# A change to a kernel

A Trainium2 kernel in raw Bass. Each change is traced through the code before it is run; then its result is given, and at the end why.

## The inputs

From the reference program:

~~~python
D_MODEL = 1024
BATCH = 1
SEQ = 512
DEPTH = 1
HEAD_DIM = 64
A_HEADS = 8
A_WIDTH = A_HEADS * HEAD_DIM
DECAY_LORA = 64
ICLR_LORA = 64
GATE_LORA = 160
GN_EPS = 64e-5
B_HEADS = 8
B_WIDTH = B_HEADS * HEAD_DIM
MOBA_BLOCK = 256
MOBA_TOP_K = 3
MOBA_Q_CHUNK = 16
FFN_HIDDEN = ((8 * D_MODEL // 3 + 255) // 256) * 256
RMS_EPS = 1e-6
SHIFT_WIDTH = 3 * A_WIDTH + DECAY_LORA + ICLR_LORA + GATE_LORA
PROJ_WIDTH = SHIFT_WIDTH + 3 * B_WIDTH + 2 * D_MODEL
kernel_name = "hybrid_rwkv7_moba_gated_block"
_drawn_inputs = setup_inputs
def setup_inputs(seed: int = 0) -> dict:
    key = jax.random.key(seed)
    ks = jax.random.split(key, 22)
    L = DEPTH
    f32 = jnp.float32
    def nrm(k, shape, scale):
        return jax.random.normal(k, shape, f32) * scale
    return {
        "x": nrm(ks[0], (BATCH, SEQ, D_MODEL), 1.0),
        "norm_mix_g": 1.0 + nrm(ks[1], (L, D_MODEL), 0.02),
        "w_in": nrm(ks[2], (L, D_MODEL, PROJ_WIDTH), D_MODEL ** -0.5),
        "mu_shift": jax.random.uniform(ks[3], (L, SHIFT_WIDTH), f32),
        "w0": jax.random.uniform(ks[4], (L, A_WIDTH), f32, -6.0, 0.0),
        "w_decay_up": nrm(ks[5], (L, DECAY_LORA, A_WIDTH), 0.5 * DECAY_LORA ** -0.5),
        "a0": nrm(ks[6], (L, A_WIDTH), 0.5),
        "w_iclr_up": nrm(ks[7], (L, ICLR_LORA, A_WIDTH), ICLR_LORA ** -0.5),
        "w_gate_up": nrm(ks[8], (L, GATE_LORA, A_WIDTH), GATE_LORA ** -0.5),
        "k_k": 0.85 + nrm(ks[9], (L, A_WIDTH), 0.05),
        "k_a": 1.0 + nrm(ks[10], (L, A_WIDTH), 0.05),
        "r_k": nrm(ks[11], (L, A_HEADS, HEAD_DIM), 0.1),
        "ln_x_w": 1.0 + nrm(ks[12], (L, A_WIDTH), 0.02),
        "ln_x_b": nrm(ks[13], (L, A_WIDTH), 0.02),
        "w_up_a": nrm(ks[14], (L, A_WIDTH, D_MODEL), A_WIDTH ** -0.5),
        "w_up_b": nrm(ks[15], (L, B_WIDTH, D_MODEL), B_WIDTH ** -0.5),
        "w_o": nrm(ks[16], (L, D_MODEL, D_MODEL), D_MODEL ** -0.5),
        "norm_ffn_g": 1.0 + nrm(ks[17], (L, D_MODEL), 0.02),
        "w_ffn_in": nrm(ks[18], (L, D_MODEL, 2 * FFN_HIDDEN), D_MODEL ** -0.5),
        "w_ffn_out": nrm(ks[19], (L, FFN_HIDDEN, D_MODEL), FFN_HIDDEN ** -0.5),
        "norm_final_g": 1.0 + nrm(ks[20], (D_MODEL,), 0.02),
    }
def setup_inputs(seed=0):
    import zlib
    import numpy as np
    out = dict(_drawn_inputs(seed))
    spreads = {}
    factors = {'norm_mix_g': 3.801,
     'w_decay_up': 7.212,
     'k_k': 27.079,
     'k_a': 3.041,
     'ln_x_w': 61.998,
     'ln_x_b': 59.278,
     'norm_ffn_g': 11.659,
     'norm_final_g': 8.763}
    for name, (base, spread) in spreads.items():
        noise = np.random.default_rng([zlib.crc32(name.encode()), seed]).standard_normal(out[name].shape)
        drawn = base * np.exp(spread * noise) if base else spread * noise
        out[name] = __import__('jax').numpy.asarray(drawn.astype(out[name].dtype))
    for name, factor in factors.items():
        out[name] = (out[name] * factor).astype(out[name].dtype)
    return out
~~~

## The kernel

This version passes the check below. Parts that the changes do not touch are left out, as marked.

~~~python
from contextlib import ExitStack
import concourse.bass as bass
from concourse import mybir
F32 = mybir.dt.float32
F32R = mybir.dt.float32r
U32 = mybir.dt.uint32
ALU = mybir.AluOpType
ACT = mybir.ActivationFunctionType
AX = mybir.AxisListType
P = 128
D = 1024
T = 512
KD = D // P
TT = T // P
HD = 64
AW = 512
NP_ = AW // P
NH = AW // HD
# ... lines 19 to 61 left out
def build(nc, x, norm_mix_g, w_in, mu_shift, w0, w_decay_up, a0, w_iclr_up, w_gate_up, k_k, k_a, r_k,
# ... lines 63 to 67 left out
    with ExitStack() as ctx:
        at = [(nc.sbuf_base + 31) // 32 * 32]
# ... lines 70 to 79 left out
        PS = ctx.enter_context(nc.psum_tensor("PS", [P, 8, 512], F32))
# ... lines 81 to 91 left out
        at[0] = (at[0] + ROW - 1) // ROW * ROW
# ... lines 93 to 102 left out
        at[0] = base
        lmix = sb("lmix", [P, 3, 512])
        assert at[0] <= mixers
        at[0] = base
        stage = sb("stage", [P, 2, NP_, T])
        at[0] = mixers
# ... lines 109 to 113 left out
        at[0] = mixers
        MT_rb = sb("MT_rb", [P, NH, 2, P])
        LK_rk = sb("LK_rk", [P, NH, 2, P])
        v_at = at[0]
        at[0] = mixers
# ... lines 119 to 124 left out
        at[0] = gate_at
# ... lines 126 to 132 left out
        at[0] = lora_at
        V_tok = sb("V_tok", [P, AW])
# ... lines 135 to 138 left out
        kkE_R = sb("kkE_R", [P, NP_, TT, 2, P])
# ... lines 140 to 149 left out
        at[0] = base
        sq = sb("sq", [P, NP_, T])
        kk = sb("kk", [P, NP_, T])
        at[0] = scratch
        sg = sb("sg", [P, NP_, T])
        X = sb("X", [P, NP_, T])
        at[0] = scratch
        Mfull = sb("Mfull", [P, NP_, 2, TT, P])
        inverse_at = at[0]
        at[0] = scratch
        Tc = sb("Tc", [P, NP_, 2, TT, QB])
        TTc = sb("TTc", [P, NP_, 2, TT, QB])
        U_sb = sb("U_sb", [P, NH, HD])
        TmT = sb("TmT", [P, NH, P])
        S_sb = sb("S_sb", [P, NP_, HD])
        S_tmp = sb("S_tmp", [P, NP_, HD])
        assert at[0] <= inverse_at
        at[0] = inverse_at
# ... lines 168 to 170 left out
        at[0] = inverse_at
        PR = sb("PR", [P, 2, 4, P])
        G_sb = PR[:, 0].rearrange("p h (two d) -> p (h two) d", two=2)
# ... lines 174 to 181 left out
        at[0] = top
        V_b = sb("V_b", [P, TT, AW])
        at[0] = top
        aT = sb("aT", [P, NP_, T])
        at[0] = mixers
# ... lines 187 to 194 left out
        at[0] = B_tok_at
        alibi = sb("alibi", [P, 2, T])
        assert at[0] <= kkE_at
        at[0] = kkE_at
# ... lines 199 to 202 left out
        at[0] = mixed
# ... lines 204 to 208 left out
        at[0] = base
# ... lines 210 to 216 left out
        at[0] = mix_end
        gates = sb("gates", [P, KD, 2, T])
        assert at[0] <= top
        at[0] = base
        xn2 = sb("xn2", [P, TT, D])
        junk2 = sb("junk2", [P, D])
        at[0] = base
# ... lines 224 to 364 left out
        def cols(bank, shape, **k):
            return PS[:, bank, :].rearrange(shape, **k)
# ... lines 367 to 506 left out
        def _(pool):
# ... lines 508 to 546 left out
            def rows(p):
                if p == 0:
                    pool.wait_ge(gmid_ready, 1)
                pool.tensor_tensor(gg[:, p, 0:TT - 1], kkE_R[:, p, 0:TT - 1, 1, P - 1], gmid[:, p, 1:TT], ALU.mult)\
# ... lines 551 to 553 left out
                pool.tensor_tensor(kkE_R[:, p, :, 1, :], by_chunk(rkvT[:, p, :]), kkE_R[:, p, :, 1, :], ALU.mult)\
# ... lines 555 to 570 left out
            pool.memset(TmT[:], 0.0).then_inc(T_zeros, 1)
            pool.wait_ge(rk_ready, NP_)
            pool.memset(MT_rb[:, :, 1, :], 0.0)
            pool.memset(LK_rk[:], 0.0).then_inc(score_zeros, 1)
            def place_T(c):
# ... lines 576 to 584 left out
                for q in range(NQ):
# ... lines 586 to 589 left out
                    link(pool.tensor_copy(TmT[r, :, r].rearrange("i (b a) j -> i b a j", b=2),
# ... lines 591 to 639 left out
        def _(act):
# ... lines 641 to 705 left out
            def exps(p):
# ... lines 707 to 710 left out
                act.activation(kkE_R[:, p, :, 1, :], by_chunk(X[:, p, :]), ACT.Exp, scale=-CDEC)
                act.activation(Kt[:, p, :], X[:, p, :], ACT.Exp, scale=CDEC)
                act.activation(kkE_R[:, p, :, 0, :], by_chunk(sg[:, p, :]), ACT.Exp, scale=-CDEC).then_inc(E_ready, 1)
# ... lines 714 to 729 left out
            def tokens(c):
                for i, (dst, bank) in enumerate(((V_tok, 2), (B_tok, 3), (K_tok, 0))[0:3 if c < TT - 1 else 1]):
# ... lines 732 to 735 left out
                    act.activation(dst[:], PS[:, bank, :], ACT.Copy).then_inc(tok_ready, 1)
            def join_32(c, half):
# ... lines 738 to 742 left out
                act.activation(TmT[lo, :, hi], PS[lo, 6 + half, 256:512].rearrange("p (h c) -> p h c", c=QB),
                               ACT.Copy).then_inc(T_ready, 1)
            def join_64(c, half):
                act.wait_ge(zz_mm, 4 * c + 2 + half + 1)
                act.activation(TmT[0:HD, 4 * half:4 * half + 4, HD:P],
                               PS[0:HD, 6 + half, 0:256].rearrange("p (h d) -> p h d", d=HD), ACT.Copy)\
                   .then_inc(T_ready, 1)
            def minus_u(c):
                for half in range(2):
# ... lines 752 to 755 left out
                    act.activation(U_sb[:, 4 * half:4 * half + 4, :],
# ... lines 757 to 915 left out
        def _(dve):
# ... lines 917 to 992 left out
            def key_rows(p):
                dve.wait_ge(kk_ready, p + 1)
                dve.wait_ge(E_ready, p + 1)
                e = kkE_R[:, p, :, 0, :]
# ... lines 997 to 1017 left out
            def scores(c):
                if c == 0:
                    dve.wait_ge(score_zeros, 1)
                for q in range(8):
# ... lines 1022 to 1025 left out
                    dst = (MT_rb if q < 4 else LK_rk)[:, h:h + 2]
# ... lines 1027 to 1040 left out
            def state_g(c):
                for half in range(2):
                    dve.wait_ge(g_mm, 2 * c + half + 1)
                    dve.tensor_copy(G_sb[:, 4 * half:4 * half + 4, :],
# ... lines 1045 to 1048 left out
            def state(c):
# ... lines 1050 to 1052 left out
                if c:
                    link(dve.tensor_tensor(S_tmp[:], src, S_sb[:], ALU.add))
                    dve.wait_ge(y_mm, c + 1)
                    dve.tensor_tensor(S_sb[:], S_tmp[:], wide(gg[:, :, c], HD), ALU.mult).then_inc(S_ready, 1)
                else:
                    dve.tensor_tensor(S_sb[:], src, wide(gg[:, :, c], HD), ALU.mult).then_inc(S_ready, 1)
# ... lines 1059 to 1252 left out
        def _(pe):
            def three(out_, a_hi, a_lo, b_hi, b_lo, start, stop):
                pe.matmul(out_, a_hi, b_hi, start=start, stop=False)
                pe.matmul(out_, a_hi, b_lo, start=False, stop=False)
                return pe.matmul(out_, a_lo, b_hi, start=False, stop=stop)
            def project(u, fourth, bank, width=P, act_=(hT_hi, hT_lo), k0=0, nk=KD, fresh=None):
                q = fourth % NSPL
                for k in range(nk):
# ... lines 1261 to 1263 left out
                    ins = three(PS[0:width, bank, :], w_hi[:, q, w], w_lo[:, q, w], act_[0][:, k, :],
# ... lines 1265 to 1299 left out
            def key_products(p):
# ... lines 1301 to 1309 left out
                for c in range(TT):
                    for odd in range(2):
                        r = slice(HD * odd, HD * odd + HD)
                        ins = pe.matmul(PS[:, b + odd, c * P:(c + 1) * P], kkE_R[r, p, c, 0, :],
# ... lines 1314 to 1316 left out
            def scores(c):
# ... lines 1318 to 1329 left out
                for q in range(0, 8, 2):
                    bank_free(q)
                    bank_free(q + 1)
                    for i in range(2):
                        for odd in range(2):
                            r = slice(HD * odd, HD * odd + HD)
                            p = 2 * (q % 4 // 2) + i
                            ins = pe.matmul(PS[:, (q + odd) % 4, i * 2 * P:(i + 1) * 2 * P],
                                            (Bt if q < 4 else Kt)[r, p, cs],
                                            kkE_R[r, p, c, :, :].rearrange("p a b -> p (a b)"),
                                            start=True, stop=True)
                            if i == 1:
                                ins.then_inc(score_mm, 1)
                    if c:
                        fill(c, 0, 2 + q // 2, 1)
            def tokens(c):
                cs = slice(c * P, (c + 1) * P)
                for i, (bank, sd) in enumerate(((2, 7), (3, 8), (0, 5))[0:3 if c < TT - 1 else 1]):
                    pe.wait_ge(score_ready, 8 * c + sd)
                    for p in range(NP_):
                        src = (rkvT[:, 8 + p, cs], Bt[:, p, cs], Kt[:, p, cs])[i]
                        ins = pe.transpose(PS[:, bank, p * P:(p + 1) * P], src, ident[:])
                    ins.then_inc(tok_mm, 1)
            def products_32(c, half):
                lo, hi = slice(HD * half, HD * half + QB), slice(HD * half + QB, HD * half + HD)
                if half == 0:
                    pe.wait_ge(score_ready, 8 * c + 4)
                    if c == 0:
                        pe.wait_ge(t_loaded, 16 * NQ)
                        pe.wait_ge(TTc_ready, 1)
                        pe.wait_ge(vb_ready, TT)
                        pe.wait_ge(bonv_ready, NP_)
                    else:
                        pe.wait_ge(yc_ready, c)
                if c:
                    pe.wait_ge(G_ready, 2 * (c - 1) + half + 1)
                for h in range(NH):
                    ins = pe.matmul(PS[hi, 4 + half, QB * h:QB * h + QB], MT_rb[lo, h, 0, hi], Tc[lo, h % 4, h // 4, c, :],
                                    start=True, stop=True, tile_position=(HD * half, HD * half + QB))
                ins.then_inc(pr_mm, 1)
            def products_64(c, half):
                pe.wait_ge(T_ready, 4 * c + 2)
                for i in range(4):
                    h = 4 * half + i
                    ins = pe.matmul(PS[HD:P, 4 + half, i * HD:i * HD + HD], MT_rb[0:HD, h, 0, HD:P], Tm[0:HD, h, :],
                                    start=True, stop=True)
                ins.then_inc(pr_mm, 1)
            def merge_32(c, half):
                lo, hi = slice(HD * half, HD * half + QB), slice(HD * half + QB, HD * half + HD)
                pe.wait_ge(pr_ready, 4 * c + half + 1)
                if c:
                    pe.wait_ge(U_ready, 2 * (c - 1) + half + 1)
                else:
                    pe.wait_ge(m_odd_ready, NP_)
                if half:
                    pe.wait_ge(fill_ready, 2 * c + 1)
                for h in range(NH):
                    w = PR[hi, h // 4, h % 4, 0:QB]
                    tt = TTc[hi, h % 4, h // 4, c, :]
                    if half == 0:
                        pe.matmul(PS[hi, 6, QB * h:QB * h + QB], tt, w, start=True, stop=True,
                                  tile_position=(QB, QB))
                    ins = pe.matmul(PS[lo, 6 + half, 256 + QB * h:256 + QB * h + QB], w, tt,
                                    start=True, stop=True, tile_position=(HD * half + QB, HD * half))
                ins.then_inc(zz_mm, 1)
            def merge_64(c, half):
                pe.wait_ge(pr_ready, 4 * c + 2 + half + 1)
                pe.wait_ge(T_ready, 4 * c + 2)
                for i in range(4):
                    ins = pe.matmul(PS[0:HD, 6 + half, i * HD:(i + 1) * HD], PR[HD:P, half, i, 0:HD],
                                    TmT[HD:P, 4 * half + i, HD:P], start=True, stop=True)
                ins.then_inc(zz_mm, 1)
            def fill(c, i, k0, nk):
                u = U_QK + 2 * c + i
                q = u % NSPL
                for k in range(k0, k0 + nk):
                    if k == 0:
                        take(u)
                        if i == 0 and c == 0:
                            pe.wait_ge(vb_ready, 1)
                        if i and c < TT - 1:
                            pe.wait_ge(tok_ready, 3 * c + 2)
                        elif i:
                            pe.wait_ge(score_ready, 8 * c + 8)
                    w = slice(k * P, (k + 1) * P)
                    ins = three(PS[:, FILL_BANK[i], :], w_hi[:, q, w], w_lo[:, q, w], hT_hi[:, k, :], hT_lo[:, k, :], k == 0,
# ... lines 1416 to 1421 stand in the diff
                if c:
                    pe.wait_ge(S_ready, c)
                pe.wait_ge(pr_ready, 4 * (c + 1))
# ... lines 1425 to 1440 stand in the diff
                for half in range(2):
                    pe.wait_ge(G_ready, 2 * c + half + 1)
# ... lines 1443 to 1450 stand in the diff
                for h in range(NH):
                    r = slice(HD * (h % 2), HD * (h % 2) + HD)
                    hc = slice(h * HD, (h + 1) * HD)
                    o = PS[r, 0, (h // 2) * HD:(h // 2 + 1) * HD]
                    pe.matmul(o, K_tok[:, hc], V_tok[:, hc], start=True, stop=False)
                    ins = pe.matmul(o, B_tok[:, hc], U_sb[:, 4 * (h % 2) + h // 2, :], start=False, stop=True)
                ins.then_inc(s_mm, 1)
            def outputs(c):
                pe.wait_ge(U_ready, 2 * c + 2)
                pe.wait_ge(G_ready, 2 * c + 2)
                for odd, bank in ((0, 4), (1, 5)):
# ... lines 1462 to 1475 stand in the diff
                if c + 1 < TT:
                    pe.wait_ge(score_ready, 8 * (c + 1) + 8)
                for p in range(NP_):
                    ins = pe.transpose(PS[:, 1, p * P:(p + 1) * P],
                                       yT[:, p, :], ident[:])
                ins.then_inc(yT_mm, 1)
            for u in range(N_SHIFT):
                take(u)
                if u >= 3:
                    pe.wait_ge(mixed_ready, u - 1)
                project(u, u, shift_bank(u), GH if u in (U_LORA + 1, U_LORA + 2) else P, fresh=0 if u == 0 else None)\
                    .then_inc(w_used, 1)
                if u in (3, 4):
                    lora(2 * (u - 3))
                    lora(2 * (u - 3) + 1)
                if 4 <= u < 8:
                    key_norm(u - 4)
                if u in (9, 11):
                    key_products(u - 9)
                    key_products(u - 8)
            def gate_rows():
                for p in range(NP_):
                    if p == NP_ - 1:
                        pe.wait_ge(mixed_ready, N_SHIFT)
                    for k in range(2):
                        ins = pe.matmul(PS[:, 1 + p, :], wupg[:, k, p * P:(p + 1) * P], gdT[:, k, :],
                                        start=k == 0, stop=k == 1)
                ins.then_inc(gate_mm, 1)
            def bonus_rows(p):
                pe.wait_ge(rk_ready, p + 1)
                pe.wait_ge(gate_ready, p + 1)
                pe.matmul(PS[:, 1 + p, :], blk1[:], rk[:, p, :], start=True, stop=True).then_inc(bonus_mm, 1)
            for j in range(4):
                u = U_VB + j
                q = u % NSPL
                take(u)
                if j == 0:
                    pe.wait_ge(nrm2_ready, NP_)
                    pe.wait_ge(mixed_ready, N_SHIFT - 1)
                    pe.wait_ge(m_even_ready, NP_)
                    pe.wait_ge(m_odd_ready, NP_)
                for kk_ in range(2):
                    k = 2 * j + kk_
                    w = slice(512 * kk_, 512 * kk_ + 512)
                    for t in range(TT):
                        ts = slice(t * P, (t + 1) * P)
                        ins = three(PS[:, VB_BANK[t], :], hT_hi[:, k, ts], hT_lo[:, k, ts], w_hi[:, q, w], w_lo[:, q, w],
                                    k == 0, k == KD - 1)
                ins.then_inc(w_used, 1)
                if j == 0:
                    gate_rows()
                if j == 2:
                    for p in range(NP_):
                        bonus_rows(p)
            for c in range(TT):
                more = c + 1 < TT
                scores(c)
                tokens(c)
                fill(c, 0, 6, 2)
                if c:
                    y_T(c - 1)
                products_32(c, 0)
                fill(c, 1, 0, 1)
                products_32(c, 1)
                fill(c, 1, 1, 1)
                merge_32(c, 0)
                merge_32(c, 1)
                fill(c, 1, 2, 1)
                products_64(c, 0)
                products_64(c, 1)
                fill(c, 1, 3, 1)
                merge_64(c, 0)
                merge_64(c, 1)
                solve(c)
                fill(c, 1, 5, 2)
                if more:
                    state(c)
                fill(c, 1, 7, 1)
                outputs(c)
            def attn_scores(m):
# ... lines 1556 to 1703 left out
~~~

## The check

Each version is built for the chip and then run in the instruction-level simulator with its race detector on. The run must end, and the outputs must be finite and agree with the reference within bounds. A version can fail by a data race, a semaphore race, a deadlock, NaN or inf, wrong values, a read of memory that it has not written, or a refusal by the build. The simulator fills memory that was never written with NaN and refuses most reads of bytes that still belong to an earlier tile. The race detector takes semaphore waits and drains, with what follows from them, as order. Queue order serves between TensorE's matmuls and transposes, except in the row-tile case below; on another engine it does not order a compute instruction's write after an earlier compute instruction's read, whatever the distance. It also counts as data races, when nothing orders them, two engines on one PSUM bank and 32-partition quadrant, reads included; two matmuls from different row tiles of one tiling mode into one bank and quadrant; and two Pool instructions in which different Q7 cores both read or both write the same 16 partitions, the cores being counted from each operand's start partition. A wait on an engine's compute instruction covers its earlier compute instructions. Most reads of SBUF or PSUM bytes last written under another tensor's name are refused, padding included.

## Change 1, to the kernel above

~~~diff
--- before.py
+++ after.py
@@ -1416,6 +1416,12 @@
                                 k == KD - 1)
                 if k == KD - 1:
                     ins.then_inc(w_used, 1)
+            def halves(out_, lhs, rhs, start, stop):
+                pe.matmul(out_[0:HD], lhs[:, 0:HD], rhs, start=start, stop=stop)
+                return pe.matmul(out_[HD:P], lhs[:, HD:P], rhs, start=start, stop=stop)
+            def from_state(out_, lhs, rhs, stop):
+                pe.matmul(out_[0:HD], lhs[:, 0:HD], rhs, start=False, stop=stop)
+                return pe.matmul(out_[HD:P], lhs[:, HD:P], rhs, start=False, stop=stop)
             def solve(c):
                 pe.wait_ge(tok_ready, 3 * c + (3 if c < TT - 1 else 1))
                 pe.wait_ge(score_ready, 8 * c + 8)
@@ -1425,16 +1431,16 @@
                 for odd in range(2):
                     for i in range(4):
                         h = 2 * i + odd
-                        ins = pe.matmul(PS[:, 4 + odd, i * HD:(i + 1) * HD], LK_rk[:, 4 * odd + i, 0, :],
-                                        V_tok[:, h * HD:(h + 1) * HD], start=i == 0 or c == 0, stop=c == 0)
+                        ins = halves(PS[:, 4 + odd, i * HD:(i + 1) * HD], LK_rk[:, 4 * odd + i, 0, :],
+                                    V_tok[:, h * HD:(h + 1) * HD], start=i == 0 or c == 0, stop=c == 0)
                     if c == 0:
                         ins.then_inc(g_mm, 1)
                 if c:
                     for i in range(4):
                         for odd in range(2):
                             r = slice(HD * odd, HD * odd + HD)
-                            ins = pe.matmul(PS[:, 4 + odd, i * HD:(i + 1) * HD], kkE_R[r, i, c, 0, :], S_sb[r, i, :],
-                                            start=False, stop=i == 3)
+                            ins = from_state(PS[:, 4 + odd, i * HD:(i + 1) * HD], kkE_R[r, i, c, 0, :], S_sb[r, i, :],
+                                             stop=i == 3)
                             if i == 3:
                                 ins.then_inc(g_mm, 1)
                 fill(c, 1, 4, 1)
@@ -1443,8 +1449,8 @@
                     pe.wait_ge(T_ready, 4 * (c + 1))
                     for i in range(4):
                         h = 4 * half + i
-                        ins = pe.matmul(PS[:, 6 + half, i * HD:(i + 1) * HD], TmT[:, h, :], G_sb[:, h, :],
-                                        start=True, stop=True)
+                        ins = halves(PS[:, 6 + half, i * HD:(i + 1) * HD], TmT[:, h, :], G_sb[:, h, :],
+                                    start=True, stop=True)
                     ins.then_inc(u_mm, 1)
             def state(c):
                 pe.wait_ge(U_ready, 2 * c + 2)
@@ -1462,14 +1468,14 @@
                     for i in range(4):
                         h, sh = 2 * i + odd, 4 * odd + i
                         o = PS[:, bank, i * HD:(i + 1) * HD]
-                        pe.matmul(o, LK_rk[:, sh, 1, :], V_tok[:, h * HD:(h + 1) * HD], start=i == 0, stop=False)
-                        ins = pe.matmul(o, MT_rb[:, sh, 1, :], U_sb[:, sh, :], start=False, stop=c == 0 and i == 3)
+                        halves(o, LK_rk[:, sh, 1, :], V_tok[:, h * HD:(h + 1) * HD], start=i == 0, stop=False)
+                        ins = halves(o, MT_rb[:, sh, 1, :], U_sb[:, sh, :], start=False, stop=c == 0 and i == 3)
                 if c:
                     for i in range(4):
                         for odd, bank in ((0, 4), (1, 5)):
                             r = slice(HD * odd, HD * odd + HD)
-                            ins = pe.matmul(PS[:, bank, i * HD:(i + 1) * HD], kkE_R[r, i, c, 1, :], S_sb[r, i, :],
-                                            start=False, stop=i == 3)
+                            ins = from_state(PS[:, bank, i * HD:(i + 1) * HD], kkE_R[r, i, c, 1, :], S_sb[r, i, :],
+                                             stop=i == 3)
                 ins.then_inc(y_mm, 1)
             def y_T(c):
                 pe.wait_ge(yn_ready, c + 1)
~~~

### Trace

1. The hunks, in order.
- Hunk 1 adds `halves` and `from_state`. Each issues two matmuls, on `out_[0:HD]` with `lhs[:, 0:HD]` and on `out_[HD:P]` with `lhs[:, HD:P]`, and returns the second.
- Hunk 2, `solve`: the `LK_rk`×`V_tok` and `kkE_R`×`S_sb` matmuls into banks 4 and 5 are split; semaphore `g_mm`.
- Hunk 3, `solve`: `TmT`×`G_sb` into banks 6 and 7 is split; `u_mm`.
- Hunk 4, `outputs`: three products into banks 4 and 5 are split; `y_mm`.

No buffer, bank number, wait or increment count is altered.

2. Shapes. With `HD = 64` and `P = 128`, every `lhs` is two-dimensional with 128 columns.
- `LK_rk[:, sh, 0, :]`, `MT_rb[:, sh, 1, :]` and `TmT[:, h, :]` are [128, 128], so each half is [128, 64].
- `kkE_R[r, i, c, 0, :]` is [64, 128], so each half is [64, 64].

The matmul computes `lhsT.T @ rhs`, so columns 0:64 of `lhs` give output partitions 0:64, and columns 64:128 give partitions 64:128. The union is the old [128, 64] output, element for element, with the same contraction. The second half starts 64 elements in, which stays element-aligned.

3. Are the new operands legal? Outputs start at PSUM partition 0 or 64 and span 64 partitions. The Trainium skill, page "TensorE: Matmul & The Clock Gate", states that the tile position must match the operands' start partitions, row from SBUF and column from PSUM, at 0/32/64/96. The new positions are:
- `halves`: row 0, column 0 or 64, K=128, M=64. `state` issues this form without `tile_position`: `o = PS[r, 0, ...]` with `K_tok[:, hc]`, for both values of `r`.
- `from_state`: row 0 or 64, column 0 or 64, K=64, M=64. `products_64` has row 0 with column 64, and `merge_64` has row 64 with column 0. Positions (0,0) and (64,64) are new, and both lie on the allowed grid.

All four starts satisfy the stated rule. The dtype default of `sb` is left out.

4. Written-bits in `solve`. The Trainium skill, page "PSUM — Partial Sum Buffer", states that a first matmul clears the bits of the whole bank, but only on the quadrants it writes, and that groups in different quadrants of one bank are independent. The question: does the second half's `start=True` clear the first half's bits? The first half writes quadrants 0 and 1, the second quadrants 2 and 3, so it does not.
- c=0: `start=True, stop=True` for every i; columns 0:64 up to 192:256 are each overwritten once per half.
- c=1, bank 4: i=0 clears quadrants 0–1 and writes columns 0:64, then clears 2–3 and writes the same columns there. i=1..3 find clear bits and overwrite. `from_state` then finds every bit set in columns 0:256 on all four quadrants and adds.
- c=2 and c=3 repeat c=1; bank 5 mirrors bank 4 with `odd=1`.

The stop flag at `i == 3` is passed to both halves, so each pair of quadrants sees the flag sequence that the whole bank saw before.

5. Written-bits in hunks 3 and 4. Hunk 3 has `start=True, stop=True` throughout, so nothing accumulates. In `outputs`, i=0 runs low-start, high-start, low-add, high-add. The low add comes after the high start, which left the bits of quadrants 0–1 alone, so `MT_rb`×`U_sb` adds onto `LK_rk`×`V_tok`. For i=1..3 the first pair overwrites on clear bits and the second pair adds. For c=1..3 `from_state` adds on top. The sums equal the old ones.

6. Semaphores. Both helpers return the later matmul, and `then_inc` goes on it. The TensorE page states that matmuls start and end in program order, so the increment also covers the low half, and the check counts a wait as covering earlier instructions of that engine.
- `g_mm`: two increments at c=0, two at `i == 3` for each later c, 8 in all. `state_g` waits for `2 * c + half + 1`, which is 1, 2 at c=0 and 7, 8 at c=3.
- At c≥1 the first increment sits on the high half of (i=3, odd=0), the last write to bank 4; only bank 5 is written after it.
- `u_mm` keeps one increment per `half`, `y_mm` one per chunk.

7. Row tiles: this is where the tiling mode shifts. `from_state` was K=64, M=128 and is now K=64, M=64, the shape of `products_64` and `merge_64`. The check counts two matmuls from different row tiles of one mode into one bank and quadrant as a race, and queue order does not serve there. The 64×64 writers printed are:
- `products_64`: row tile 0, banks 4 and 5, partitions 64:128.
- `merge_64`: row tile 64, banks 6 and 7, partitions 0:64.
- `from_state`, odd=0: row tile 0, bank 4, all quadrants.
- `from_state`, odd=1: row tile 64, bank 5, all quadrants.

Bank 4 sees only row tile 0. Bank 5, quadrants 2–3, now receives row tile 0 from `products_64(c, 1)` and row tile 64 from `from_state`. The question: does a semaphore lie between them, in both directions?

8. `products_64(c, 1)` then `from_state` in `solve(c)`. `pr_mm` is incremented four times per chunk, the fourth on the last matmul of `products_64(c, 1)`. `solve` has `pe.wait_ge(pr_ready, 4 * (c + 1))`: 8 at c=1, 16 at c=3. `merge_64(c, 1)` already waits for `4 * c + 2 + half + 1`, the same value, before reading `PR[HD:P, half, i, 0:HD]`, the evacuated product. The code that increments `pr_ready` is left out. The printed waits tie the fourth count to that evacuation, so the wait puts `solve` and `outputs` of the chunk after the row-tile-0 writes.

9. `from_state` in chunk c then `products_64(c+1, 1)`. The last such write is the high half of (i=3, odd=1) in `outputs(c)`, which carries `y_mm`. `products_32(c+1, 0)` has `pe.wait_ge(yc_ready, c)`, evaluated at 2 after `outputs(1)` and at 3 after `outputs(2)`. The incrementer of `yc_ready` is left out. A printed chain also exists: `products_64(c+1, ·)` waits for `T_ready` at `4 * c + 2`, which `join_32` increments after reading the outputs of `merge_32(c+1, ·)` in banks 6 and 7; those matmuls follow `outputs(c)` on TensorE. After `outputs(3)` the main loop ends and the attention code is left out. At c=0 `from_state` is not called.

10. The `halves` mode, K=128 and M=64, has the single row tile 0. The two halves differ only in column tile and write disjoint quadrants. `state` shares the mode but writes bank 0. `products_32` and `merge_32` are 32×32 tiles, a different mode.

11. Reads and neighbours. `rhs` is read twice instead of once and `lhs` in two parts; no byte or tensor name is new. All reads lie after the same waits (`tok_ready`, `score_ready`, `S_ready`, `G_ready`, `T_ready`, `U_ready`) and at or before the incrementing matmul, so `dve.wait_ge(y_mm, c + 1)` still guards the rewrite of `S_sb`. No space is added, and no wait is added that could close a cycle.

12. Weighing. Values, flags and counts come out equal. The riskiest new access is the `from_state` write from row tile 64 into bank 5, quadrants 2–3, now in the same mode as `products_64`. It is closed by `pe.wait_ge(pr_ready, 4 * (c + 1))` on one side and by the `yc_ready` and `T_ready` waits on the other. A data race there is the first residual risk, a build refusal the second. The version is expected to pass.

Verdict before the run: it passes the check (chance of passing: 88 in 100).

### Result

The version passed the check. It also gave the right result on a Trainium2 chip.

## Why change 1 passed

A near version failed with a data race:

~~~text
PsumBankConflict: PSUM bank conflict (core 0): PE WRITE(PS) and the earlier PE WRITE(PS) both use PSUM bank 5, partitions 0-31, and nothing orders them: the earlier instruction is PE instruction #896 and engine PE is only synchronized with PE instructions through #870. PSUM collision: two Tensor Engine matmuls from different row tiles (stationary operands at SBUF partitions 0 and 64, tiling mode 64x64) write the same PSUM bank quadrant (partitions 0-63 and 0-63) without ordering. The PE array runs different row tiles of one tiling mode concurrently; on trn2 this is NRT error 1004 (PSUM_COLLISION) at 4 or more fp32 columns per matmul and silently wrong sums at 1-2 columns.
[cut]
~~~

From that version to this one:

~~~diff
--- before.py
+++ after.py
@@ -1417,6 +1417,6 @@
                 if k == KD - 1:
                     ins.then_inc(w_used, 1)
-            def lower(out_, lhs, rhs, start, stop):
-                pe.matmul(out_[0:HD], lhs[0:HD, 0:HD], rhs[0:HD], start=start, stop=stop)
+            def halves(out_, lhs, rhs, start, stop):
+                pe.matmul(out_[0:HD], lhs[:, 0:HD], rhs, start=start, stop=stop)
                 return pe.matmul(out_[HD:P], lhs[:, HD:P], rhs, start=start, stop=stop)
             def from_state(out_, lhs, rhs, stop):
@@ -1432,5 +1432,5 @@
                     for i in range(4):
                         h = 2 * i + odd
-                        ins = lower(PS[:, 4 + odd, i * HD:(i + 1) * HD], LK_rk[:, 4 * odd + i, 0, :],
+                        ins = halves(PS[:, 4 + odd, i * HD:(i + 1) * HD], LK_rk[:, 4 * odd + i, 0, :],
                                     V_tok[:, h * HD:(h + 1) * HD], start=i == 0 or c == 0, stop=c == 0)
                     if c == 0:
@@ -1450,5 +1450,5 @@
                     for i in range(4):
                         h = 4 * half + i
-                        ins = lower(PS[:, 6 + half, i * HD:(i + 1) * HD], TmT[:, h, :], G_sb[:, h, :],
+                        ins = halves(PS[:, 6 + half, i * HD:(i + 1) * HD], TmT[:, h, :], G_sb[:, h, :],
                                     start=True, stop=True)
                     ins.then_inc(u_mm, 1)
@@ -1469,6 +1469,6 @@
                         h, sh = 2 * i + odd, 4 * odd + i
                         o = PS[:, bank, i * HD:(i + 1) * HD]
-                        lower(o, LK_rk[:, sh, 1, :], V_tok[:, h * HD:(h + 1) * HD], start=i == 0, stop=False)
-                        ins = lower(o, MT_rb[:, sh, 1, :], U_sb[:, sh, :], start=False, stop=c == 0 and i == 3)
+                        halves(o, LK_rk[:, sh, 1, :], V_tok[:, h * HD:(h + 1) * HD], start=i == 0, stop=False)
+                        ins = halves(o, MT_rb[:, sh, 1, :], U_sb[:, sh, :], start=False, stop=c == 0 and i == 3)
                 if c:
                     for i in range(4):
~~~

The closest call is bank 5, partitions 0-63, in `solve` at c≥1. The `LK_rk`×`V_tok` matmuls (row tile 0) are followed by `from_state` with `kkE_R[r, i, c, 0, :]` at odd=1 (row tile 64, 64x64), and no wait lies between them. `outputs` has the same pairing.

The deciding rule is in the message: different row tiles of one tiling mode may not write one bank quadrant unordered. The Trainium skill, page "PSUM — Partial Sum Buffer", reports the same measurement; its vendor quotation names no mode.

The protecting line is `pe.matmul(out_[0:HD], lhs[:, 0:HD], rhs, ...)` in `halves`. It contracts over 128 partitions, so its mode differs from that of `from_state`. The near version's `lower` used `lhs[0:HD, 0:HD], rhs[0:HD]`, which is 64x64 at row tile 0. That matches the message: stationary partitions 0 and 64, bank 5.

The pair is likely `lower`'s low half at odd=1, i=3 and a following `from_state` low half. Counting on from the last `products_64` matmul as #870, `fill` gives 3, `merge_64` 8, bank 4 8 and bank 5 7, which lands on #896.

`from_state` is the same in both versions; only the mode of its neighbour protects it here. For mixed modes the evidence is the correct result on the chip.

The trace in hindsight. Steps 7 and 10 decided it: step 7 sorted writers by tiling mode, and step 10 placed `halves` at K=128, M=64. The trace paired `halves` with `from_state` in bank 5 only for the written-bits (steps 4 and 5), and never compared the row tiles and modes of that pair, which has no wait between; step 12 ranked `products_64` as the partner instead.

Step 9 is false in "A printed chain also exists": the waits of `join_32` are left out, so that link is inferred. Steps 8 and 9 also rested on the unprinted incrementers of `pr_ready` and `yc_ready`, and step 3 on the unprinted `sb` dtype.

The pass settles both doubts of step 12: the build accepts the new tile positions, and the detector found no unordered pair between `products_64` and `from_state`.

To carry over. When a change alters a matmul's K or M, recompute its tiling mode and row tile, and compare it with every matmul into the same bank and quadrant, first with its neighbours in the same accumulation group, where no semaphore lies. Two different row tiles of one mode there need a wait or an explicit drain between them.
